# A change to a kernel

A Trainium2 kernel in raw Bass. Each change is traced through the code before it is run; then its result is given, and at the end why.

## The inputs

From the reference program:

~~~python
D_MODEL = 1024
BATCH = 1
SEQ = 256
DEPTH = 1
PLE_DIM = 256
SGU_CHUNK = 128
SGU_GROUPS = 8
SGU_WIDTH = D_MODEL
SGU_GROUP_DIM = SGU_WIDTH // SGU_GROUPS
ATT_HEADS = 16
HEAD_DIM = 64
ATT_WIDTH = ATT_HEADS * HEAD_DIM
MOBA_BLOCK = 256
MOBA_TOPK = 3
Q_CHUNK = 64
REL_BUCKETS = 32
REL_MAX_DIST = 1024
D_FF = 4 * D_MODEL
EPS = 1e-6
SPLITS = (SGU_WIDTH, SGU_WIDTH, ATT_WIDTH, ATT_WIDTH, ATT_WIDTH, D_MODEL, D_MODEL)
IN_COLS = sum(SPLITS)
_gather_blocks = jax.vmap(jax.vmap(lambda blocks, idx: blocks[idx]))
SSD_HEAD_DIM = 64
D_SSD = D_MODEL
SSD_HEADS = D_SSD // SSD_HEAD_DIM
SSD_GROUPS = 2
SSD_STATE = 128
CONV_K = 4
SSD_CHUNK = 128
CONV_CH = D_SSD + 2 * SSD_GROUPS * SSD_STATE
ATTN_HEAD_DIM = 64
D_ATTN = D_MODEL
ATTN_Q_HEADS = D_ATTN // ATTN_HEAD_DIM
ATTN_KV_HEADS = 2
Q_PER_KV = ATTN_Q_HEADS // ATTN_KV_HEADS
D_KV = ATTN_KV_HEADS * ATTN_HEAD_DIM
WINDOW = 128
ATTN_SCALE = ATTN_HEAD_DIM ** -0.5
D_MIX = D_SSD + D_ATTN
MOE_GROUPS = 8
TOP_K = 2
def setup_inputs(seed=0):
    out = dict(first_inputs(seed))
    for name, value in second_inputs(seed + 1).items():
        if name != "x":
            out[name + "_2"] = value
    return out
def setup_inputs(seed=0):
    import zlib
    import numpy as np
    out = dict(_drawn_inputs(seed))
    spreads = {}
    factors = {'ln_v_g': 3.988,
     'ln_v_b': 6.666,
     'norm_ple_g': 5.083,
     'conv_b_2': 2.727,
     'd_skip_2': 6.491,
     'ssd_norm_2': 3.778,
     'attn_sinks_2': 5.111,
     'attn_norm_2': 2.793,
     'norm_ffn_2': 4.178,
     'norm_final_2': 2.818}
    for name, (base, spread) in spreads.items():
        noise = np.random.default_rng([zlib.crc32(name.encode()), seed]).standard_normal(out[name].shape)
        drawn = base * np.exp(spread * noise) if base else spread * noise
        out[name] = __import__('jax').numpy.asarray(drawn.astype(out[name].dtype))
    for name, factor in factors.items():
        out[name] = (out[name] * factor).astype(out[name].dtype)
    return out
~~~

## The kernel

This version passes the check below. Parts that the changes do not touch are left out, as marked.

~~~python
from contextlib import ExitStack
import math
import numpy as np
import concourse.bass as bass
from concourse import mybir
F32 = mybir.dt.float32
F32R = mybir.dt.float32r
I32 = mybir.dt.int32
ALU = mybir.AluOpType
ACT = mybir.ActivationFunctionType
AX_X = mybir.AxisListType.X
P = 128
D = 1024
S = 256
MT = S // P
# ... lines 16 to 23 left out
CT = 12
TAPS = 4
NE, EG = 64, 8
FE = 512
# ... lines 28 to 33 stand in the diff
HALF = 2048
Q_SCALE = DH ** -0.5
PANELS = ([("v", 0), ("v", 1), ("u", 0), ("u", 1), ("q", 0), ("q", 1), ("k", 0), ("k", 1),
           ("va", 0), ("va", 1), ("gb", 0), ("gb", 1), ("ga", 0), ("ga", 1), ("wo", 0), ("wo", 1)]
# ... lines 38 to 59 left out
def program(nc, x_in, p_in, norm_mix_g, w_in, w_sgu, b_sgu, ln_v_g, ln_v_b, rel_bias, w_out, norm_ffn_g,
# ... lines 61 to 81 left out
    with ExitStack() as ctx:
        def sb(name, shape, dt=F32):
            return ctx.enter_context(nc.sbuf_tensor(name, shape, dt))
        def sem(name):
            return ctx.enter_context(nc.semaphore(name))
# ... lines 87 to 96 left out
        h_hi, heT, pick_r, pick_g, put, gates_seen, hT = in_turn(
# ... lines 98 to 101 left out
        hid_hi, hid_lo, t_hi, t_lo, xeT, _, h_e, y_lo, y_hi, areas = in_turn(
# ... lines 103 to 110 left out
        ident = sb("ident", [P, P])
# ... lines 112 to 118 left out
        stats = sb("stats", [P, 16])
# ... lines 120 to 130 left out
        def area(n, k=1):
            return areas[:, n:n + k, :].rearrange("p a n -> p (a n)")
# ... lines 133 to 136 left out
        xn = rows_area(9)
# ... lines 138 to 151 left out
        q2T, xraw, xc, sz = (cols_area(0), area(1, 2)[:, 0:CT * (S + TAPS - 1)].rearrange("p (c t) -> p c t", c=CT),
                             area(3, 2)[:, 0:CT * S].rearrange("p (c t) -> p c t", c=CT), rows_area(5))
        scale_row = area(6)[:, 0:S]
        xtok, xdt, y, att = rows_area(6), rows_area(7), rows_area(8), rows_area(9)
        k2T = area(4)[:, 1024:1536].rearrange("p (g t) -> p g t", g=2)
        v2 = area(4)[:, 1536:1792].rearrange("p (m c) -> p m c", m=MT)
        b_tok = area(4)[:, 1792:2048].rearrange("p (g n) -> p g n", g=2)
        dt_cols = area(3)[0:HEADS, 0:S]
        decay = area(1).rearrange("p (h l) -> p h l", h=HEADS)
        state = area(2)[:, 0:1024]
        xde = area(2)[:, 1024:2048]
# ... lines 163 to 173 stand in the diff
        marks = marks.rearrange("p (m e) -> p m e", m=MT)
        def routing(at, *dims):
            n = MT * math.prod(dims)
            letters = "abc"[:len(dims)]
            spec = f"p (m {' '.join(letters)}) -> p m {' '.join(letters)}"
            return area(3)[:, at:at + n].rearrange(spec, m=MT, **dict(zip(letters, dims)))
# ... lines 180 to 184 left out
        banks = [ctx.enter_context(nc.psum_tensor(f"bank{b}", [P, 512], F32)) for b in range(8)]
# ... lines 186 to 190 left out
        gains_loaded, out_stored = sem("gains_loaded"), sem("out_stored")
# ... lines 192 to 196 left out
        rows_turned, cols_ready, ws_turned, wsT_ready = (sem("rows_turned"), sem("cols_ready"), sem("ws_turned"),
                                                         sem("wsT_ready"))
        line_ready, line_copied, p_turned, pT_ready = sem("line_ready"), sem("line_copied"), sem("p_turned"), sem("pT_ready")
        squares, mean_ready, root_ready, rstd_ready = sem("squares"), sem("mean_ready"), sem("root_ready"), sem("rstd_ready")
# ... lines 201 to 208 stand in the diff
        merged, x_ready, hid_squared, hid_rounded, hid_ready = (sem("merged"), sem("x_ready"), sem("hid_squared"),
                                                                sem("hid_rounded"), sem("hid_ready"))
        pT_rounded = sem("pT_rounded")
        proj_done, sink_ready = sem("proj_done"), sem("sink_ready")
# ... lines 213 to 223 left out
        pair_landed = {(w, e): sem(f"{w}{e}_landed") for w in ("gate", "odd_gate", "up", "down")
                       for e in range(2)}
        picked, gathered, xe_a, xe_d = sem("picked"), sem("gathered"), sem("xe_by_scalar"), sem("xe_by_vector")
        gated, upped, silu_ready, he_ready = sem("gated"), sem("upped"), sem("silu_ready"), sem("he_ready")
        he_turned, heT_ready, put_turned, put_ready = sem("he_turned"), sem("heT_ready"), sem("put_turned"), sem("put_ready")
# ... lines 229 to 236 stand in the diff
            count = [0]
            def link(ins):
                count[0] += 1
                ins.then_inc(step, 1)
                eng.wait_ge(step, count[0])
# ... lines 242 to 259 left out
        def expert_panel(w, e, odd):
            s = {"up": 0, "down": 2, "gate": 4}[w] + e
            place = area(6 + 2 * e, 2) if w == "gate" and not odd else slots[:, s, :]
            return place.rearrange("p (k n) -> p k n", k=4 if w == "down" else 8)
# ... lines 264 to 266 left out
        X_MLP, X_PLE, X_OUT1, X_MIX2, X_MOE = 4, 8, 10, 14, 18
# ... lines 268 to 276 left out
        def _(sp):
            sp.dma_start(x[:, :, :], x_in[0].rearrange("(m p) c -> p m c", p=P)).then_inc(x_loaded, 16)
            def load_rows():
# ... lines 280 to 282 left out
                sp.dma_start(final_rows, norm_final_g.rearrange("(c p) -> c p", p=P)).then_inc(rows_loaded, 16)
                for name, (first, n) in ROWS.items():
# ... lines 285 to 293 left out
                    sp.dma_start(small_rows[first:first + n], src).then_inc(rows_loaded, 16)
            for q in range(2 * NP):
                p, (kind, j) = q // 2, PANELS[q // 2]
                k = shape(p)[0] // 2
                if q >= RAW:
                    sp.wait_ge(w_ready, q - RAW + 1)
# ... lines 300 to 303 left out
                if q == 1:
                    sp.dma_start(table[0:BUCKETS, :], rel_bias).then_inc(table_loaded, 16)
                    sp.dma_start(area(6)[0:BUCKETS + 1, 0:LINE], bucket_of_line).then_inc(bucket_loaded, 16)
                    sp.dma_start(w_s, w_sgu[0].rearrange("g t s -> t g s")).then_inc(ws_loaded, 16)
                if q == 3:
                    sp.dma_start(ln_vecs[:, 0, :], ln_v_g.to_broadcast([P, D])).then_inc(ln_loaded, 16)
                    sp.dma_start(ln_vecs[:, 1, :], ln_v_b.to_broadcast([P, D])).then_inc(ln_loaded, 16)
                if q == 11:
                    for n, v in enumerate((dt_bias, a_log, d_skip, attn_sinks)):
                        sp.dma_start(heads4[:, n, :], v.to_broadcast([P, HEADS])).then_inc(heads_loaded, 16)
                    sp.dma_start(dtw[:, :, :], columns(w_in_2, 2560, HEADS)).then_inc(dtw_loaded, 16)
            def load(w, i, pair, odd, beyond):
                weights, used = {"gate": (w_gate, gated), "up": (w_up, upped), "down": (w_down, downed)}[w]
                tokens = [None if beyond is None else tokens_of(pair, e) for e in range(2)]
                if not isinstance(i, int) or (w == "gate" and i > 1) or (w != "gate" and i > 0):
                    sp.wait_ge(used, i - 1 if w == "gate" else i)
                for e in range(2):
                    if isinstance(i, int) and (w, i) == ("gate", 0):
                        sp.wait_ge(turned, 4 * T_SSD + 4)
                    elif isinstance(i, int) and (w, i, e) == ("up", 0, 0):
                        sp.wait_ge(w_ready, 2 * NP)
                    elif isinstance(i, int) and (w, i, e) in (("up", 0, 1), ("down", 0, 0)):
                        sp.wait_ge(panel_done, NP - 1)
                    elif isinstance(i, int) and (w, i) in (("down", 0), ("gate", 1)):
                        sp.wait_ge(panel_done, NP)
                    cond = {} if beyond is None else {"cond": tokens[e] > beyond}
                    sp.dma_start(expert_panel(w, e, odd), weights[0, 2 * pair + e].rearrange("(p k) n -> p k n", p=P),
                                 **cond).then_inc(pair_landed["odd_gate" if w == "gate" and odd else w, e], 16)
# ... lines 332 to 343 stand in the diff
            sp.wait_ge(marks_done, 1)
            fullest = sp.value_load(count_i[0:1, NE:NE + 1], min_val=0, max_val=S)
            rest_of_pass(0, 0)
            with sp.If(fullest > SLOTS):
                with sp.Fori(1, PASSES) as r:
                    for w in ("gate", "up", "down"):
# ... lines 350 to 359 stand in the diff
            for made in (ident[:, :], window[:, :]):
                nc.gpsimd.memset(made, 0.0)
            for made in (upper[:, :], above[:, :], one[:, :], ones[:, :]):
                link(nc.gpsimd.memset(made, 1.0))
            nc.gpsimd.affine_select(out=ident[:, :], in_=ident[:, :], compare_op=ALU.not_equal, fill=1.0, base=0,
# ... lines 365 to 384 left out
            pool.dma_start(final_g, norm_final_g.rearrange("(a n) -> a n", a=1).to_broadcast([P, D])).then_inc(final_loaded, 16)
            pool.dma_start(p_rows, p_in[0, 0].rearrange("(m p) c -> p m c", p=P)).then_inc(p_loaded, 16)
            for half in range(2):
                at = slice(512 * half, 512 * half + 512)
                pool.wait_ge(x_ready, X_MLP + 2 * half + 2)
                if half == 0:
                    pool.wait_ge(final_loaded, 16)
# ... lines 392 to 395 left out
            for m in range(MT):
                nc.gpsimd.tensor_scalar(x[:, m, :], xg[:, m, :], stats[:, 8 + m:9 + m], 1.0, ALU.mult, ALU.mult).then_inc(x_ready, 1)
            nc.gpsimd.memset(xraw[:, :, 0:TAPS - 1], 0.0).then_inc(pads_zero, 1)
            pool.wait_ge(row_ready, 1)
            for j in range(3):
                pool.wait_ge(emptied_a, emptied("a", AT["xbc", j]))
                part = xraw[:, 4 * j:4 * j + 2, TAPS - 1:]
                nc.gpsimd.tensor_tensor(part, part, scale_row.unsqueeze(1).to_broadcast([P, 2, S]), ALU.mult).then_inc(xbc_scaled, 1)
            pool.wait_ge(y_gated, 1)
            pool.dma_start(gains[:, 0, :], norm_ffn_2.to_broadcast([P, D])).then_inc(gains_loaded, 16)
# ... lines 406 to 412 stand in the diff
            for half in range(2):
                pool.wait_ge(x_ready, X_OUT1 + 2 * half + 2)
                for m in range(MT):
                    to, row, gain = (v.rearrange(order, k=KT)[:, :, 64 * half:64 * half + 64]
                                     for v, order in ((t_all[:, m, :], "t (k p) -> t k p"), (x[:, m, :], "t (p k) -> t k p"),
                                                      (gains[:, 0, :], "t (p k) -> t k p")))
# ... lines 419 to 423 left out
        def _(act):
            link = linker(act, act_step)
            act_ = nc.scalar.activation
            def sum_squares(src, n, squared, first=0):
                for i in range(D // n):
                    part = slice(n * i, n * i + n)
                    last = act_(squared[:, 0, part], src[:, 0, part], ACT.Square,
                                accum_out=stats[:, first + i:first + i + 1])
                last.then_inc(squares, 1)
# ... lines 433 to 435 left out
            def norm(t, n_stats):
                norms[0] += 1
                act.wait_ge(mean_ready, norms[0])
                act_(stats[:, 4:4 + n_stats], stats[:, 4:4 + n_stats], ACT.Sqrt).then_inc(root_ready, 1)
# ... lines 440 to 518 left out
            act_(xn[:, 1, :], x[:, 1, :], ACT.Copy, scale=stats[:, 9:10]).then_inc(xn_a, 1)
# ... lines 520 to 528 left out
            act_(stats[:, 14:16], stats[:, 14:16], ACT.Sqrt).then_inc(v_root, 1)
# ... lines 530 to 584 left out
            act.wait_ge(x_ready, X_PLE)
# ... lines 586 to 590 left out
            act_(stats[:, 4:8], stats[:, 4:8], ACT.Sqrt).then_inc(root_ready, 2)
# ... lines 592 to 613 left out
            for j in range(3):
                act.wait_ge(conv_ready, 4 * j + 4)
                part = xc[:, 4 * j:4 * j + 4, :].rearrange("p c t -> p (c t)")
                act_(part, part, ACT.Silu).then_inc(xc_ready, 1)
# ... lines 618 to 630 left out
            for n in range(8):
                act.wait_ge(seg_ready, n + 1)
                part = decay[:, 4 * (n % 4):4 * (n % 4) + 4, :].rearrange("p h l -> p (h l)")
                act_(part, part, ACT.Exp).then_inc(decay_exp, 1)
# ... lines 635 to 645 left out
            for half in range(2):
                turn(T_FFN2, (2 * half + 1,))
                for m in range(MT):
                    part = slice(512 * half, 512 * half + 512)
                    last = act_(rows_area(2)[:, m, part], x[:, m, part], ACT.Square,
                                accum_out=stats[:, 2 * half + m:2 * half + m + 1])
            last.then_inc(squares, 1)
            norm(T_FFN2, MT)
            act.wait_ge(rstd_ready, norms[0])
            for m in range(MT):
                act.wait_ge(t_made, 3 + m)
                link(act_(t_all[:, m, :], t_all[:, m, :], ACT.Copy, scale=stats[:, 8 + m:9 + m]))
                act_(t_hi[:, m, :], t_all[:, m, :], ACT.Copy).then_inc(t_rounded, 1)
            act.wait_ge(route_max, 1)
            act_(step_exp, steps, ACT.Exp)
            act_(group_exp, from_top, ACT.Exp).then_inc(route_exp, 1)
            def gather(couple, half, bank=0):
                act.wait_ge(gathered, 4 * couple + 2 * half + 1)
# ... lines 664 to 669 stand in the diff
                    gather(couple + 1, 0)
                act.wait_ge(he_turned, i + 1)
                act_(heT[:, :, :].rearrange("p c s -> p (c s)"), banks[2][:, :], ACT.Copy).then_inc(heT_ready, 1)
                act.wait_ge(put_turned, i + 1)
                if not first:
                    act.wait_ge(ye_d, i)
                act_(gates_seen[:, :], banks[3][:, 0:S], ACT.Copy, accum_out=gate_of_slot).then_inc(gate_kept, 1)
# ... lines 677 to 684 stand in the diff
            experts(0, 0, first=True)
            experts(0, 1)
            act.wait_ge(marks_done, 1)
            fullest = act.value_load(count_i[0:1, NE:NE + 1], min_val=0, max_val=S)
            with act.Fori(1, PAIRS // 2 - 1) as j:
                experts(j, 0)
                experts(j, 1)
            experts(PAIRS // 2 - 1, 0)
            experts(PAIRS // 2 - 1, 1, last=True)
            with act.If(fullest > SLOTS):
                with act.Fori(1, PASSES) as r:
                    gather(r * (PAIRS // 2), 0)
                    gather(r * (PAIRS // 2), 1, 2)
                    with act.Fori(0, PAIRS // 2 - 1) as j:
                        experts(r * (PAIRS // 2) + j, 0)
# ... lines 700 to 708 stand in the diff
            mm, turn_tile = nc.tensor.matmul, nc.tensor.transpose
            def banks_empty(p):
                for engine, s in (("a", emptied_a), ("d", emptied_d)):
                    if emptied(engine, p):
                        pe.wait_ge(s, emptied(engine, p))
            def turn(t, places=range(4)):
                src, _ = TURNS[t]
                for b in places:
                    for k in (2 * b, 2 * b + 1):
                        for m in range(MT):
                            at = S * (k % 2) + P * m
                            last = turn_tile(turn_bank(t, b)[:, at:at + P], src[:, m, P * k:P * k + P], ident[:, :])
# ... lines 721 to 723 left out
            def product(psum, a, a_at, b, b_at, start, stop, shared=False):
                for n, (i, j) in enumerate(((0, 0), (0, 1), (1, 0))):
                    last = mm(psum, a[i][a_at], b[j][b_at], start=(start and n == 0), stop=(stop and n == 2),
                              skip_group_check=shared)
# ... lines 728 to 759 left out
            def part(kind, j, half, quarters):
# ... lines 761 to 769 left out
            def scores(n, q, k, k_tile):
# ... lines 771 to 776 left out
                mm(bank[:, S:S + P], q[r, head // 2, 0:P], k[r, k_tile, 0:P], start=True, stop=True).then_inc(scored, 1)
# ... lines 778 to 784 left out
            def values(n, v, c0):
# ... lines 786 to 789 left out
                mm(bank[:, 448:512], softT[:, b, 128:256], v[:, 1, c0:c0 + DH], start=False, stop=True).then_inc(heads_out, 1)
# ... lines 791 to 793 left out
            turn_tile(banks[4][:, NROWS:NROWS + KT], final_rows, ident[0:KT, 0:KT]).then_inc(rows_turned, 1)
# ... lines 795 to 800 left out
            pe.wait_ge(table_ones, 1)
# ... lines 802 to 851 left out
            for j in range(8):
# ... lines 853 to 870 left out
                for k in range(KT):
                    if k % 4 == 0:
                        pe.wait_ge(w_ready, 2 * p + k // 4 + 1)
                    if j == 7 and k == 4:
                        pe.wait_ge(p_kept, 4)
                        pe.wait_ge(x_ready, 2)
# ... lines 877 to 884 left out
            pe.wait_ge(x_ready, X_MLP)
# ... lines 886 to 892 left out
            pe.wait_ge(x_ready, X_MLP + 2)
# ... lines 894 to 898 left out
            pe.wait_ge(x_ready, X_PLE)
# ... lines 900 to 1023 left out
            pe.wait_ge(x_ready, X_OUT1 + 2)
# ... lines 1025 to 1027 left out
            def route(half):
                pe.wait_ge(hT_d, 4 * T_FFN2 + half + 1)
                pe.wait_ge(hT_a, 4 * T_FFN2 + half + 1)
                for m in range(MT):
                    for k in range(4 * half, 4 * half + 4):
                        last = mm(banks[m][:, 0:72], hT[:, k, P * m:P * m + P], routerw[:, k, :], start=(k == 0), stop=(k == KT - 1))
                return last
            route(0)
# ... lines 1036 to 1044 stand in the diff
            mm(ranks[:, 0:NE], above_b, marks[:, 0, :], start=True, stop=True)
            mm(ranks[:, NE:2 * NE], ones_b, marks[:, 0, :], start=True, stop=False)
            mm(ranks[:, NE:2 * NE], above_b, marks[:, 1, :], start=False, stop=True)
            mm(ranks[:, 2 * NE:3 * NE], ones_b, marks[:, 0, :], start=True, stop=False)
            mm(ranks[:, 2 * NE:3 * NE], ones_b, marks[:, 1, :], start=False, stop=True).then_inc(ranks_made, 1)
            def gather(couple, half, first_bank=0):
                for b in range(2):
                    for k in range(4 * half + 2 * b, 4 * half + 2 * b + 2):
                        for m in range(MT):
                            for t in (t_hi, t_lo):
                                last = mm(banks[first_bank + b][:, S * (k % 2):S * (k % 2) + S], t[:, m, P * k:P * k + P],
# ... lines 1056 to 1067 stand in the diff
                pe.wait_ge(xe_a, 2 * couple + 2)
                pe.wait_ge(xe_d, 2 * couple + 2)
                for w, bank, done in (("gate", banks[2], gated), ("up", banks[3], upped)):
                    if w == "up" and not first_one:
                        pe.wait_ge(put_ready, i)
                    for e in range(2):
                        if w == "gate":
                            pe.wait_ge(pair_landed["odd_gate" if odd else w, e], 16 * (couple + 1))
# ... lines 1076 to 1081 stand in the diff
                    last.then_inc(done, 1)
                if not first_one:
                    pe.wait_ge(ye_a, 2 * i)
                    pe.wait_ge(ye_d, i)
                if odd and not last_one:
# ... lines 1087 to 1093 stand in the diff
                last.then_inc(he_turned, 1)
                pe.wait_ge(picked_g, couple + 1)
                for m in range(MT):
                    last = turn_tile(banks[3][:, P * m:P * m + P], pick_g[:, m, 2 * odd:2 * odd + 2, :].rearrange("p e s -> p (e s)"),
                                     ident[:, :])
                last.then_inc(put_turned, 1)
                if odd and not last_one:
                    pe.wait_ge(xe_a, 2 * couple + 3)
# ... lines 1102 to 1121 stand in the diff
                pe.wait_ge(marks_done, 1)
                gather(first, 1, 2)
                experts(first, 0, first_one=True)
                experts(first, 1)
            def rest_of_pass(first):
                with pe.Fori(1, PAIRS // 2 - 1) as j:
                    experts(first + j, 0)
                    experts(first + j, 1)
# ... lines 1130 to 1152 stand in the diff
            tt, ts, stt = nc.vector.tensor_tensor, nc.vector.tensor_scalar, nc.vector.scalar_tensor_tensor
            copy, recip = nc.vector.tensor_copy, nc.vector.reciprocal
            norms = [0]
            def sum_squares(src, n, squared, first=1):
                for i in range(D // n):
                    part = slice(n * i, n * i + n)
                    last = nc.vector.tensor_tensor_reduce(squared[:, 1, part], src[:, 1, part], src[:, 1, part], 1.0, 0.0,
                                                          ALU.mult, ALU.add, stats[:, first + i:first + i + 1])
                link(last)
            def rstd(n_stats, width, in_halves=False):
                norms[0] += 1
                dve.wait_ge(squares, norms[0])
                if in_halves:
                    link(tt(stats[:, 0:n_stats], stats[:, 0:n_stats], stats[:, n_stats:2 * n_stats], ALU.add))
                ts(stats[:, 4:4 + n_stats], stats[:, 0:n_stats], 1.0 / width, EPS, ALU.mult, ALU.add).then_inc(mean_ready, 1)
                dve.wait_ge(root_ready, norms[0])
                recip(stats[:, 8:8 + n_stats], stats[:, 4:4 + n_stats]).then_inc(rstd_ready, 1)
                dve.wait_ge(rstd_ready, norms[0])
# ... lines 1171 to 1194 left out
            def hidden(j, next_split):
                dve.wait_ge(emptied_a, emptied("a", AT["ff1", j]))
                for b in range(2):
                    part = hid[:, 1024 * (j % 2) + 512 * b:1024 * (j % 2) + 512 * b + 512]
                    tt(part, part, part, ALU.mult).then_inc(hid_squared, 1)
                split_panel(next_split)
                for b in range(2):
                    part = hid[:, 1024 * (j % 2) + 512 * b:1024 * (j % 2) + 512 * b + 512]
# ... lines 1203 to 1205 left out
                    tt(rest, part, rounded, ALU.subtract).then_inc(hid_ready, 1)
# ... lines 1207 to 1229 left out
            def head_scores(n):
# ... lines 1231 to 1236 left out
                if n < HEADS:
                    tt(soft[:, b, 0:S], bank[:, 0:S], mask, ALU.add)
                    tt(soft[:, b, S:384], bank[:, S:384], own, ALU.add).then_inc(scores_taken, 1)
                else:
                    stt(soft[:, b, 0:S], bank[:, 0:S], mix_scale[:, 1:2], mask, ALU.mult, ALU.add)
                    stt(soft[:, b, S:384], bank[:, S:384], mix_scale[:, 0:1], own, ALU.mult, ALU.add).then_inc(scores_taken, 1)
# ... lines 1243 to 1259 left out
            nc.vector.memset(table[BUCKETS:BUCKETS + 1, :], 1.0).then_inc(table_ones, 1)
# ... lines 1261 to 1263 left out
            ts(xn[:, 0, :], x[:, 0, :], stats[:, 8:9], None, ALU.mult).then_inc(xn_d, 1)
            dve.wait_ge(rows_turned, 1)
            copy(cols[:, :], banks[4][:, 0:NROWS + KT]).then_inc(cols_ready, 1)
# ... lines 1267 to 1274 left out
            copy(soft[0:HEADS, :, :].rearrange("p a b -> p (a b)")[:, 0:LINE], banks[5][0:HEADS, :]).then_inc(line_copied, 1)
            dve.wait_ge(ws_turned, 1)
            copy(w_sT[:, 0:4, :].rearrange("p g t -> p (g t)"), banks[6][:, :])
            copy(w_sT[:, 4:8, :].rearrange("p g t -> p (g t)"), banks[7][:, :]).then_inc(wsT_ready, 1)
# ... lines 1279 to 1287 left out
            ts(stats[:, 14:16], stats[:, 14:16], 1.0 / D, EPS, ALU.mult, ALU.add).then_inc(v_mean, 1)
# ... lines 1289 to 1293 left out
            for m in range(MT):
                vm = v_rows[:, m, :]
                link(stt(vm, vm, stats[:, 14 + m:15 + m], ln_vecs[:, 0, :], ALU.mult, ALU.mult))
                tt(vm, vm, ln_vecs[:, 1, :], ALU.add).then_inc(v_normed, 1)
# ... lines 1298 to 1316 left out
            def merge(half):
# ... lines 1318 to 1323 left out
                tt(yb[:, :, at], yb[:, :, at], u_rows[:, :, at], ALU.add).then_inc(merged, 1)
# ... lines 1325 to 1357 left out
            def add_mlp(half):
                dve.wait_ge(panel_done, AT["ff2", 6 + half] + 1)
                for m in range(MT):
                    part = x[:, m, 512 * half:512 * half + 512]
                    stt(part, banks[4 + 2 * m + half][:, :], ffn_scale[:, m:m + 1], part, ALU.mult, ALU.add).then_inc(x_ready, 1)
# ... lines 1363 to 1369 left out
            dve.wait_ge(x_ready, X_MLP)
# ... lines 1371 to 1375 left out
            def add_ple(half):
# ... lines 1377 to 1379 left out
                for m in range(MT):
                    dve.wait_ge(emptied_a, emptied("a", AT["pg", half]) - 1 + m)
                    link(tt(gate_rows[:, m, at], gate_rows[:, m, at], p_proj[:, m, at], ALU.mult))
                    tt(x[:, m, at], x[:, m, at], gate_rows[:, m, at], ALU.add).then_inc(x_ready, 1)
# ... lines 1384 to 1390 left out
            dve.wait_ge(x_ready, X_PLE)
# ... lines 1392 to 1396 left out
            dve.wait_ge(squares, norms[0])
# ... lines 1398 to 1400 left out
            ts(stats[:, 6:8], stats[:, 6:8], 1.0 / D, EPS, ALU.mult, ALU.add).then_inc(mean_ready, 2)
# ... lines 1402 to 1407 left out
            copy(scale_row, banks[5][:, 0:S]).then_inc(row_ready, 1)
# ... lines 1409 to 1419 left out
            stt(dts[:, 1], dts[:, 0], -1.0, dts[:, 0], ALU.mult, ALU.max).then_inc(dt_in, 1)
# ... lines 1421 to 1423 left out
            ts(dts[:, 3], dts[:, 2], 1.0, None, ALU.add).then_inc(dt_in, 1)
# ... lines 1425 to 1468 left out
            for b in (0, 2):
                dve.wait_ge(x_turned, b + 1)
                copy(xtok[:, b // 2, 0:512], banks[b][:, :]).then_inc(xtok_d, 1)
# ... lines 1472 to 1502 left out
            def decays(n):
                m, q = n // 4, n % 4
                dve.wait_ge(decay_exp, n + 1)
                part = decay[:, 4 * q:4 * q + 4, :]
                tt(part, part, cbm[:, m, q // 2:q // 2 + 1, :].to_broadcast([P, 4, P]), ALU.mult).then_inc(decay_ready, 1)
            for m in range(MT):
# ... lines 1509 to 1516 left out
                for half in range(2):
                    part = y[:, m, 512 * half:512 * half + 512]
# ... lines 1519 to 1536 left out
            for m in range(MT):
                for g in range(SSD_G):
                    part = y[:, m, 512 * g:512 * g + 512]
# ... lines 1540 to 1543 left out
            dve.wait_ge(x_ready, X_OUT1)
            for half in range(2):
                dve.wait_ge(panel_done, NP - 1 + half)
                for m in range(MT):
                    part = x[:, m, 512 * half:512 * half + 512]
                    tt(part, banks[4 + 2 * m + half][:, :], part, ALU.add).then_inc(x_ready, 1)
# ... lines 1550 to 1583 left out
            def finish_routing():
                link(nc.vector.tensor_reduce(gate_sum[:, 0, :], ranks[:, 2 * NE:3 * NE], AX_X, ALU.max))
                copy(count_i[:, 0:NE], ranks[:, 2 * NE:3 * NE])
                copy(count_i[:, NE:NE + 1], gate_sum[:, 0, :]).then_inc(marks_done, 1)
# ... lines 1588 to 1602 left out
            def choose(couple, at_pair, first=False):
                if not first:
                    dve.wait_ge(gathered, 4 * couple)
                    dve.wait_ge(picked_g, couple)
                at = bass.ds(at_pair * 4, 4)
                tt(pick_r[:, :, :, :], slots4, place[:, :, at].unsqueeze(3).to_broadcast([P, MT, 4, SLOTS]), ALU.is_equal).then_inc(picked, 1)
            def choose_gates(couple, at_pair):
                at = bass.ds(at_pair * 4, 4)
                dve.wait_ge(picked, couple + 1)
                tt(pick_g[:, :, :, :], pick, one_hot[:, 3][:, :, at].unsqueeze(3).to_broadcast([P, MT, 4, SLOTS]), ALU.mult).then_inc(picked_g, 1)
            def gather(couple, half, bank=1):
                dve.wait_ge(gathered, 4 * couple + 2 * half + 2)
                copy(xeT[:, 4 * half + 2:4 * half + 4].rearrange("p k o s -> p (k o s)"), banks[bank][:, :]).then_inc(xe_d, 1)
            def experts(couple, at_pair, odd, first=False, last=False):
                i = 2 * couple + odd
                if not odd and not last:
                    choose(couple + 1, at_pair + 1)
                dve.wait_ge(silu_ready, i + 1)
                dve.wait_ge(upped, i + 1)
                tt(h_e[:, :], banks[3][:, :], h_e[:, :], ALU.mult).then_inc(he_ready, 1)
                if odd and not last:
                    gather(couple + 1, 0)
                    gather(couple + 1, 1)
                    dve.wait_ge(put_turned, i + 1)
                    choose_gates(couple + 1, at_pair + 1)
                dve.wait_ge(gate_kept, i + 1)
# ... lines 1629 to 1639 stand in the diff
            gather(0, 0)
            gather(0, 1, 3)
            choose_gates(0, 0)
            experts(0, 0, 0, first=True)
            experts(0, 0, 1)
            fullest = dve.value_load(count_i[0:1, NE:NE + 1], min_val=0, max_val=S)
            with dve.Fori(1, PAIRS // 2 - 1) as j:
                experts(j, j, 0)
                experts(j, j, 1)
            experts(PAIRS // 2 - 1, PAIRS // 2 - 1, 0, last=True)
            experts(PAIRS // 2 - 1, PAIRS // 2 - 1, 1, last=True)
            with dve.If(fullest > SLOTS):
                for r in range(1, PASSES):
                    couples = PAIRS // 2
                    ts(place, place, -float(SLOTS), None, ALU.add).then_inc(moved, 1)
                    dve.wait_ge(moved, r)
# ... lines 1656 to 1658 left out
                    choose_gates(r * couples, 0)
                    with dve.Fori(0, couples - 1) as j:
                        experts(r * couples + j, j, 0)
# ... lines 1662 to 1676 stand in the diff
        'attn_norm_2', 'w_out_2', 'norm_ffn_2', 'w_router_group_2', 'w_router_expert_2', 'w_gate_2', 'w_up_2',
        'w_down_2', 'norm_final_2']
def bucket_line():
    distance = np.arange(LINE) - (P - 1)
# ... lines 1681 to 1684 left out
    line = np.zeros((BUCKETS + 1, LINE), np.float32)
# ... lines 1686 to 1701 left out
~~~

## The check

Each version is built for the chip and then run in the instruction-level simulator with its race detector on. The run must end, and the outputs must be finite and agree with the reference within bounds. A version can fail by a data race, a semaphore race, a deadlock, NaN or inf, wrong values, a read of memory that it has not written, or a refusal by the build. The simulator fills memory that was never written with NaN and refuses most reads of bytes that still belong to an earlier tile.

## Change 1, to the kernel above

~~~diff
--- before.py
+++ after.py
@@ -28,6 +28,7 @@
 SLOTS = 64
 PAIRS = NE // 2
 PASSES = S // SLOTS
+EARLY = 20
 EPS = 1e-6
 MASKED = -1e30
 RAW = 3
@@ -163,11 +164,10 @@
         cbm = sb("cbm_all", [P, 512])[:, :].rearrange("p (m g l) -> p m g l", m=MT, g=2)
         dts = dts_all[:, :].rearrange("p (n m h) -> p n m h", n=16, m=MT)
         t_all = rows_area(1)
-        zeros = area(4)[:, 0:256].bitcast(mybir.dt.bfloat16)
         gains = rows_area(5)
         routerw = area(4)[:, 512:512 + KT * (EG + NE)].rearrange("p (k n) -> p k n", k=KT)
         pick = pick_r[:, :, :, :].bitcast(F32)
-        gate_of_slot = stats[:, 0:1]
+        gate_of_slot = stats[:, 12:13]
         logits = area(3)[:, 0:144].rearrange("p (m e) -> p m e", m=MT)
         one_hot = area(3)[:, 1100:1100 + 768].rearrange("p (n m e) -> p n m e", n=6, m=MT)
         marks, above_b, ones_b = (area(3)[:, 1100 + 128 * n:1100 + 128 * n + 64].bitcast(mybir.dt.bfloat16) for n in range(3))
@@ -201,8 +201,7 @@
         xn_a, xn_d, turned, hT_a, hT_d = sem("xn_by_scalar"), sem("xn_by_vector"), sem("turned"), sem("hT_by_scalar"), sem("hT_by_vector")
         v_mean, v_root, v_normed = sem("v_mean"), sem("v_root"), sem("v_normed")
         xg_ready = sem("xg_ready")
-        table_ones, final_loaded, zeros_made, picked_g, moved = (sem("table_ones"), sem("final_loaded"), sem("zeros_made"),
-                                                                 sem("picked_g"), sem("moved"))
+        table_ones, final_loaded, picked_g, moved = (sem("table_ones"), sem("final_loaded"), sem("picked_g"), sem("moved"))
         sgu_mixed, ya_ready = sem("sgu_mixed"), sem("ya_ready")
         scored, scores_taken, peak_ready, probs_ready = sem("scored"), sem("scores_taken"), sem("peak_ready"), sem("probs_ready")
         probs_turned, softT_ready, heads_out, heads_kept = sem("probs_turned"), sem("softT_ready"), sem("heads_out"), sem("heads_kept")
@@ -229,8 +228,10 @@
         gate_kept, flags_made = sem("gate_kept"), sem("flags_made")
         mix_gain, p_kept, row_made, row_ready, xbc_scaled = (sem("mix_gain"), sem("p_kept"), sem("row_made"), sem("row_ready"),
                                                              sem("xbc_scaled"))
-        downed, ye_a, ye_d, scattered, y_summed = sem("downed"), sem("ye_by_scalar"), sem("ye_by_vector"), sem("scattered"), sem("y_summed")
+        downed, ye_a, ye_d, scattered = sem("downed"), sem("ye_by_scalar"), sem("ye_by_vector"), sem("scattered")
         out_ready = sem("out_ready")
+        last_landed = {w: sem(f"last_{w}_rest_landed") for w in ("up", "down")}
+        half_downed, half_rounded, half_scattered = sem("half_downed"), sem("half_rounded"), sem("half_scattered")
         def col(name, k):
             return cols[:, ROWS[name][0] + k:ROWS[name][0] + k + 1]
         def linker(eng, step):
@@ -332,12 +333,32 @@
             def tokens_of(pair, e):
                 return sp.value_load(count_i[0:1, bass.ds(2 * pair + e, 1)], min_val=0, max_val=S)
             def rest_of_pass(first, beyond):
-                with sp.Fori(0, PAIRS // 2 - 1) as j:
+                def next_load(w, i):
+                    load(w, first + i, i, i % 2, beyond)
+                with sp.Fori(0, EARLY // 2) as j:
                     for n in (0, 1):
                         for w, ahead in (("gate", 2), ("up", 1), ("down", 1)):
                             load(w, 2 * j + n + ahead + first, 2 * j + n + ahead, (n + ahead) % 2, beyond)
-                for w in ("up", "down"):
-                    load(w, first + PAIRS - 1, PAIRS - 1, 1, beyond)
+                for i in (EARLY + 1, EARLY + 2):
+                    next_load("up", i)
+                    next_load("gate", i + 1)
+                    next_load("down", i)
+                next_load("up", EARLY + 3)
+                next_load("down", EARLY + 3)
+                for i in range(EARLY + 4, PAIRS - 1):
+                    next_load("gate", i)
+                    next_load("up", i)
+                    next_load("down", i)
+                next_load("gate", PAIRS - 1)
+                for w, weights, used in (("up", w_up, upped), ("down", w_down, downed)):
+                    tokens = [tokens_of(PAIRS - 1, e) for e in range(2)]
+                    sp.wait_ge(used, first + PAIRS - 1)
+                    k = 2 if w == "down" else 4
+                    for half in range(2):
+                        for e in range(2):
+                            source = weights[0, 2 * (PAIRS - 1) + e].rearrange("(p k) n -> p k n", p=P)
+                            sp.dma_start(expert_panel(w, e, 1)[:, k * half:k * half + k, :], source[:, k * half:k * half + k, :],
+                                         cond=tokens[e] > beyond).then_inc(last_landed[w] if half else pair_landed[w, e], 16)
             for w in ("gate", "up", "down"):
                 load(w, 0, 0, 0, None)
             load("gate", 1, 1, 1, None)
@@ -350,10 +371,11 @@
                         load(w, r * PAIRS, 0, 0, r * SLOTS)
                     load("gate", r * PAIRS + 1, 1, 1, r * SLOTS)
                     rest_of_pass(r * PAIRS, r * SLOTS)
-            for m in range(MT):
-                sp.wait_ge(out_ready, m + 1)
-                sp.dma_start(out[0, P * m:P * m + P, :], xn[:, m, :]).then_inc(out_stored, 16)
-            sp.wait_ge(out_stored, 16 * MT)
+            for n in range(2 * MT):
+                m, part = n // 2, slice(512 * (n % 2), 512 * (n % 2) + 512)
+                sp.wait_ge(out_ready, n + 1)
+                sp.dma_start(out[0, P * m:P * m + P, part], xn[:, m, part]).then_inc(out_stored, 16)
+            sp.wait_ge(out_stored, 32 * MT)
         @block.gpsimd
         def _(pool):
             link = linker(pool, pool_step)
@@ -406,7 +428,6 @@
             pool.dma_start(gains[:, 1, :], norm_final.rearrange("(a n) -> a n", a=1).to_broadcast([P, D])).then_inc(gains_loaded, 16)
             pool.dma_start(routerw[:, :, 0:EG], columns(w_router_group, 0, EG)).then_inc(router_loaded, 16)
             pool.dma_start(routerw[:, :, EG:], columns(w_router_expert, 0, NE)).then_inc(router_loaded, 16)
-            nc.gpsimd.memset(area(4)[:, 0:256], 0.0).then_inc(zeros_made, 1)
             nc.gpsimd.tensor_copy(above_b, above[:, :]).then_inc(flags_made, 1)
             nc.gpsimd.tensor_copy(ones_b, ones[:, :]).then_inc(flags_made, 1)
             pool.wait_ge(gains_loaded, 32)
@@ -664,6 +685,7 @@
                 act_(xeT[:, 4 * half:4 * half + 2].rearrange("p k o s -> p (k o s)"), banks[bank][:, :], ACT.Copy).then_inc(xe_a, 1)
             def experts(couple, odd, first=False, last=False):
                 i = 2 * couple + odd
+                closing = odd and last
                 act.wait_ge(gated, i + 1)
                 act_(h_e[:, :], banks[2][:, :], ACT.Silu).then_inc(silu_ready, 1)
                 if odd and not last:
@@ -677,8 +699,11 @@
                 if odd and not last:
                     gather(couple + 1, 1)
                 act.wait_ge(gate_kept, i + 1)
-                act.wait_ge(downed, i + 1)
                 for half in range(2):
+                    if closing and half == 0:
+                        act.wait_ge(half_downed, couple + 1)
+                    else:
+                        act.wait_ge(downed, i + 1)
                     act_(y_hi[:, 512 * half:512 * half + 512], banks[half][:, :], ACT.Copy, scale=gate_of_slot).then_inc(ye_a, 1)
             gather(0, 0)
             gather(0, 1, 2)
@@ -700,9 +725,13 @@
                         experts(r * (PAIRS // 2) + j, 1)
                     experts(r * (PAIRS // 2) + (PAIRS // 2 - 1), 0)
                     experts(r * (PAIRS // 2) + (PAIRS // 2 - 1), 1, last=True)
+                act.wait_ge(scattered, PAIRS * PASSES)
             load_roots()
-            act.wait_ge(x_ready, X_MOE)
-            sum_squares(x, D, xn)
+            act.wait_ge(half_scattered, 1)
+            for m in range(MT):
+                act_(xn[:, m, 0:512], banks[4 + 2 * m][:, :], ACT.Square, accum_out=stats[:, m:m + 1])
+            act.wait_ge(scattered, PAIRS)
+            act_(xn[:, 0, 512:], banks[5][:, :], ACT.Square, accum_out=stats[:, 2:3]).then_inc(squares, 1)
             norm(None, MT)
         @block.tensor
         def _(pe):
@@ -1036,9 +1065,8 @@
             pe.wait_ge(x_ready, X_MIX2)
             turn(T_FFN2, (2, 3))
             route(1).then_inc(routed, 1)
-            pe.wait_ge(zeros_made, 1)
             for b in range(4):
-                mm(banks[4 + b][:, :], zeros[:, 0:P], zeros, start=True, stop=False)
+                mm(banks[4 + b][:, :], ident[:, :], x[:, b // 2, 512 * (b % 2):512 * (b % 2) + 512], start=True, stop=False)
             pe.wait_ge(marks_ready, 1)
             pe.wait_ge(flags_made, 2)
             ranks = banks[3]
@@ -1056,12 +1084,28 @@
                                           pick_r[:, m, :, :].rearrange("p e s -> p (e s)"),
                                           start=(m == 0 and t is t_hi), stop=(m == 1 and t is t_lo))
                     last.then_inc(gathered, 1)
-            def scatter(i):
+            reopened = [False]
+            def scatter_half(half, m, closing=False):
+                for y in (y_hi, y_lo):
+                    last = mm(banks[4 + 2 * m + half][:, :], put[:, m, :], y[:, 512 * half:512 * half + 512],
+                              start=False, stop=closing and y is y_lo, skip_group_check=reopened[0])
+                return last
+            def scatter():
                 for m in range(MT):
                     for half in range(2):
-                        for y in (y_hi, y_lo):
-                            last = mm(banks[4 + 2 * m + half][:, :], put[:, m, :], y[:, 512 * half:512 * half + 512],
-                                      start=False, stop=False)
+                        last = scatter_half(half, m)
+                last.then_inc(scattered, 1)
+            def last_scatter(final):
+                pe.wait_ge(put_ready, 2 * final + 2)
+                pe.wait_ge(ye_a, 4 * final + 3)
+                pe.wait_ge(half_rounded, final + 1)
+                for m in range(MT):
+                    last = scatter_half(0, m, True)
+                last.then_inc(half_scattered, 1)
+                pe.wait_ge(ye_a, 4 * final + 4)
+                pe.wait_ge(ye_d, 2 * final + 2)
+                for m in range(MT):
+                    last = scatter_half(1, m, True)
                 last.then_inc(scattered, 1)
             def experts(couple, odd, first_one=False, last_one=False):
                 i = 2 * couple + odd
@@ -1076,6 +1120,8 @@
                         else:
                             pe.wait_ge(pair_landed[w, e], 16 * (i + 1))
                     for k in range(KT):
+                        if w == "up" and last_one and k == 4:
+                            pe.wait_ge(last_landed[w], 2 * (couple + 1))
                         for e in range(2):
                             last = mm(bank[SLOTS * e:SLOTS * e + SLOTS, :], xeT[:, k, odd, SLOTS * e:SLOTS * e + SLOTS],
                                       expert_panel(w, e, odd)[:, k, :], start=(k == 0), stop=(k == KT - 1))
@@ -1087,7 +1133,7 @@
                     pe.wait_ge(picked, couple + 2)
                     gather(couple + 1, 0)
                 if not odd and not first_one:
-                    scatter(i - 1)
+                    scatter()
                 pe.wait_ge(he_ready, i + 1)
                 for c in range(4):
                     last = turn_tile(banks[2][:, P * c:P * c + P], h_e[:, :].rearrange("s (p c) -> s c p", c=4)[:, c, :], ident[:, :])
@@ -1102,20 +1148,35 @@
                     pe.wait_ge(xe_d, 2 * couple + 3)
                     gather(couple + 1, 1)
                 if odd:
-                    scatter(i - 1)
+                    scatter()
                 pe.wait_ge(heT_ready, i + 1)
                 if odd and not last_one:
                     pe.wait_ge(xe_a, 2 * couple + 4)
                     pe.wait_ge(xe_d, 2 * couple + 4)
                 for e in range(2):
                     pe.wait_ge(pair_landed["down", e], 16 * (i + 1))
-                for c in range(4):
+                def down(c, half):
+                    for e in range(2):
+                        last = mm(banks[half][SLOTS * e:SLOTS * e + SLOTS, :], heT[:, c, SLOTS * e:SLOTS * e + SLOTS],
+                                  expert_panel("down", e, odd)[:, c, 512 * half:512 * half + 512],
+                                  start=(c == 0), stop=(c == 3))
+                    return last
+                for c in range(2):
                     for half in range(2):
-                        for e in range(2):
-                            last = mm(banks[half][SLOTS * e:SLOTS * e + SLOTS, :], heT[:, c, SLOTS * e:SLOTS * e + SLOTS],
-                                      expert_panel("down", e, odd)[:, c, 512 * half:512 * half + 512],
-                                      start=(c == 0), stop=(c == 3))
-                last.then_inc(downed, 1)
+                        down(c, half)
+                if odd and last_one:
+                    pe.wait_ge(last_landed["down"], 2 * (couple + 1))
+                    for half in range(2):
+                        down(2, half)
+                        if half == 0:
+                            down(3, 0).then_inc(half_downed, PAIRS // 2)
+                        else:
+                            down(3, 1).then_inc(downed, 1)
+                else:
+                    for half in range(2):
+                        down(2, half)
+                    down(3, 0)
+                    down(3, 1).then_inc(downed, 1)
             def start_pass(first):
                 pe.wait_ge(picked, first + 1)
                 gather(first, 0)
@@ -1130,23 +1191,18 @@
                 final = first + (PAIRS // 2 - 1)
                 experts(final, 0)
                 experts(final, 1, last_one=True)
-                pe.wait_ge(put_ready, 2 * final + 2)
-                pe.wait_ge(ye_a, 4 * final + 4)
-                pe.wait_ge(ye_d, 2 * final + 2)
-                scatter(2 * final + 1)
+                last_scatter(final)
             pe.wait_ge(t_rounded, MT)
             pe.wait_ge(t_ready, MT)
             start_pass(0)
             pe.wait_ge(marks_done, 1)
             fullest = pe.value_load(count_i[0:1, NE:NE + 1], min_val=0, max_val=S)
             rest_of_pass(0)
+            reopened[0] = True
             with pe.If(fullest > SLOTS):
                 with pe.Fori(1, PASSES) as r:
                     start_pass(r * (PAIRS // 2))
                     rest_of_pass(r * (PAIRS // 2))
-            for b in range(4):
-                last = mm(banks[4 + b][:, :], zeros[:, 0:P], zeros, start=False, stop=True)
-            last.then_inc(y_summed, 1)
         @block.vector
         def _(dve):
             link = linker(dve, dve_step)
@@ -1629,11 +1685,12 @@
                 if not first:
                     dve.wait_ge(scattered, i)
                 ts(put[:, :, :].rearrange("p m t -> p (m t)"), banks[3][:, 0:S], 0.0, None, ALU.is_gt).then_inc(put_ready, 1)
-                dve.wait_ge(downed, i + 1)
                 for half in range(2):
                     dve.wait_ge(ye_a, 2 * i + half + 1)
                     last_part = stt(y_lo[:, 512 * half:512 * half + 512], banks[half][:, :], gate_of_slot,
                                     y_hi[:, 512 * half:512 * half + 512].bitcast(F32), ALU.mult, ALU.subtract)
+                    if odd and last and half == 0:
+                        last_part.then_inc(half_rounded, PAIRS // 2)
                 last_part.then_inc(ye_d, 1)
             choose(0, 0, True)
             finish_routing()
@@ -1662,15 +1719,15 @@
                         experts(r * couples + j, j, 1)
                     experts(r * couples + couples - 1, couples - 1, 0, last=True)
                     experts(r * couples + couples - 1, couples - 1, 1, last=True)
-            dve.wait_ge(y_summed, 1)
-            for b in range(4):
-                part = x[:, b // 2, 512 * (b % 2):512 * (b % 2) + 512]
-                tt(part, banks[4 + b][:, :], part, ALU.add).then_inc(x_ready, 1)
-            dve.wait_ge(x_ready, X_MOE)
-            sum_squares(x, D, xn)
-            rstd(MT, D)
-            for m in range(MT):
-                stt(xn[:, m, :], x[:, m, :], stats[:, 8 + m:9 + m], gains[:, 1, :], ALU.mult, ALU.mult).then_inc(out_ready, 1)
+                dve.wait_ge(scattered, PAIRS * PASSES)
+            dve.wait_ge(scattered, PAIRS)
+            link(copy(xn[:, 1, 512:], banks[7][:, :]))
+            link(nc.vector.tensor_tensor_reduce(area(8)[:, 0:512], xn[:, 1, 512:], xn[:, 1, 512:], 1.0, 0.0, ALU.mult, ALU.add,
+                                                stats[:, 3:4]))
+            rstd(MT, D, in_halves=True)
+            for n in range(2 * MT):
+                m, part = n // 2, slice(512 * (n % 2), 512 * (n % 2) + 512)
+                stt(xn[:, m, part], banks[4 + n][:, :], stats[:, 8 + m:9 + m], gains[:, 1, part], ALU.mult, ALU.mult).then_inc(out_ready, 1)
 _INS = ['x', 'p', 'norm_mix_g', 'w_in', 'w_sgu_spatial', 'b_sgu_spatial', 'ln_v_g', 'ln_v_b', 'rel_bias', 'w_out',
         'norm_ffn_g', 'w_ff1', 'w_ff2', 'norm_ple_g', 'w_ple_gate', 'w_ple_proj', 'norm_final_g', 'norm_mix_2',
         'w_in_2', 'conv_w_2', 'conv_b_2', 'dt_bias_2', 'a_log_2', 'd_skip_2', 'ssd_norm_2', 'attn_sinks_2',
~~~

### Trace

1. Hunks in order.
   - `EARLY = 20` is added.
   - `zeros` is dropped and `gate_of_slot` moves from stats column 0 to column 12.
   - Semaphores: `zeros_made` and `y_summed` go. `last_landed` (two), `half_downed`, `half_rounded` and `half_scattered` come, a net of +3.
   - SP: `rest_of_pass` gets a shorter loop, an unrolled tail, and pair 31's up and down panels in two halves each. The output leaves in four stores.
   - Pool: the memset of `area(4)[:, 0:256]` goes.
   - ACT: the closing pair waits on `half_downed`; final squares come from banks 4, 6 and 5.
   - PE: banks 4-7 are seeded with `ident` times `x`; scatter is split; a mid-`up` wait is added; `down` is reordered; the closing zero matmuls go.
   - DVE: `downed` wait removed, `half_rounded` added, final norm reads banks 7 and 4-7.

2. SP schedule. `Fori(0, 10)`: j=0 gives gate 2,3 and up/down 1,2; j=9 gives gate 20,21 and up/down 19,20. The tail gives up 21, gate 22, down 21; up 22, gate 23, down 22; up 23, down 23; then gate, up, down for 24..30; gate 31; split up and down 31. Every index occurs once. Parity is `i % 2`, as the loop's `(n + ahead) % 2`.

3. Can this order deadlock? Gate 24 is issued after `down` 23, which waits `downed` 23, the end of pair 22. Pair 23 needs gate 23, up 23 and down 23, all issued by then. Gate 24 waits `gated` 23, so pair 22's gate read is over. Gate 31 follows down 30 (`downed` 30) and waits `gated` 30. No wait needs a load queued behind it. The special cases in `load` concern i of 0 and 1 only; for a loop value of `first`, `not isinstance(i, int)` keeps the wait.

4. Split loads. Up: `k = 4`, planes 0:4 and 4:8 of eight. Down: `k = 2`, planes 0:2 and 2:4 of four. Source and destination shapes match. The first halves bring `pair_landed[w, e]` to 16·32 = 512, which PE awaits as `16 * (i + 1)`. The second halves of e=0 and e=1 share `last_landed[w]`, total 32 per pass. PE waits `2 * (couple + 1)` = 32 at couple 15 and 64 at couple 31. The Trainium skill's DMA page warns that in-flight DMAs sharing a semaphore make partial counts meaningless; here the wait is for the full sum of both, and the preceding pass was fully awaited. Up waits at k == 4 and down before c = 2, which are the first planes of the later halves.

5. Are the panels free before the half loads? `sp.wait_ge(used, first + PAIRS - 1)` asks `upped` or `downed` ≥ 31, the last read of pair 30. The next pass asks for 32, whose increment follows the `last_landed` wait on PE. Closed.

6. The unrolled tail holds thirty ordinary `load` calls, each with two `value_load`s. How the builder assigns registers is not in the printed lines. The old body held six such `load` calls beside the tail. This remains a residual build risk, not a finding.

7. Seed of banks 4-7. `mm(banks[4 + b][:, :], ident[:, :], x[:, b // 2, ...], start=True, stop=False)` gives bank 4+b the block m = b//2, half = b%2, the same mapping as `banks[4 + 2 * m + half]`. Who wrote x and who last read those banks? DVE's `tt(part, banks[4 + 2 * m + half], part, ALU.add)` raises `x_ready` from 10 to 14, and PE waits `X_MIX2` = 14 before this. That orders both the x data and the bank reads. The dropped `zeros_made` came from Pool, which has no PSUM port, and guarded only the zeros. Operands are 128×128 stationary and 128×512 moving, one bank. The start clears the bits of that bank, and the full 512 columns on 128 partitions are written, so later `start=False` writes add.

8. Accumulation groups. The loop's scatters use `stop=False`. In `last_scatter`, `closing and y is y_lo` is true on the second matmul for each m: banks 4 and 6 close, then 5 and 7. In later passes `reopened[0]` is True, so `skip_group_check` is set; stop does not change the bits, so the sum continues. x enters the sum once only.

9. Scatter counts. `scatter()` runs in pairs 1..31, giving 31, and `last_scatter` gives 32. DVE's `wait_ge(scattered, i)` for pair 32 of an overflow pass then holds only after both halves. `4 * final + 3` = 63 is `ye_a` for half 0 of pair 31; 64 is half 1. `half_rounded` is raised by 16 and awaited at `final + 1` = 16; at final 31, 32. `ye_d` is 32. The increments of 16 on compute instructions resemble `then_inc(mean_ready, 2)`, which already exceeds one.

10. The closing down product. c = 0,1 run on both banks, then bank 0's c = 2,3 with `half_downed` += 16, then bank 1's. ACT waits 16 and reads bank 0 while PE writes bank 1: different banks. Could ACT overwrite `y_hi` still being read by pair 30's scatter? That scatter is issued before the down matmuls, and the Trainium skill's TensorE page states that matmuls complete in program order, so `half_downed` covers it. ACT's half 1 waits `downed` 32.

11. DVE without `downed`. It waits `ye_a` 2i+half+1, which ACT raises after waiting for the matching product, so the order is transitive. While DVE reads bank 0, ACT may read bank 1; DVE reads bank 1 only after ACT's read of it. For y_lo, DVE has also waited `scattered` ≥ i before `put`. Normal pairs: ACT waits `downed` i+1 before either half.

12. `gate_of_slot` in column 12. ACT's new squares write columns 0 and 1 possibly while DVE still uses the gate in its last `stt`. Would that collide? Not with column 12. Printed norm uses are 0-3, 4-7, 8-11 and 14-15. The body of `load_roots()` is left out, so its operands cannot be confirmed.

13. Final squares on ACT. After `half_scattered` ≥ 1, banks 4 and 6 are read while PE writes 5 and 7. After `scattered` ≥ 32, ACT reads bank 5 and DVE reads bank 7. No bank is shared. In overflow, both engines first wait 32·4 = 128 inside their `If`, so `half_scattered` ≥ 1 cannot admit an early read there.

14. Do xn and `area(8)` still hold live panels? Even gate panels take areas 6..9; the last is pair 30, read before `gated` 31. Pair 31's gate lies in `slots`. PE's increments come later in its order, so the writes are ordered. `gains` is in area 5, untouched. ACT writes xn row block 0 whole and row block 1's first half; DVE writes row block 1's second half. Disjoint.

15. Sums. Column 0 = bank 4, column 1 = bank 6, column 2 = bank 5, column 3 = bank 7. `rstd(..., in_halves=True)` adds 0:2 and 2:4, giving m=0 from banks 4+5 and m=1 from 6+7. DVE's copy and reduce are both in `link`, so its same-engine reads are waited for. `squares` is raised once, as the removed `sum_squares` did on ACT, so `norms[0]` agrees.

16. Output. `stt` takes one PSUM tensor (`banks[4 + n]`), one SBUF tensor and a column scalar: legal on VectorE. ACT's reads of 4-6 and xn writes are behind `squares`. n = 2m+half matches rows and columns of `out`. Four stores add 64 = `32 * MT`, and each waits `out_ready` n+1.

17. Weighing. The riskiest new access is ACT reading bank 0 and banks 4 and 6 while PE still works on their neighbours. It is closed by `then_inc(half_downed, PAIRS // 2)` on the last bank-0 matmul and by `half_scattered` on the last bank-6 matmul. Counts, mappings and buffer lifetimes all agree. What remains is unseen: the scratch of `load_roots` and register use of the unrolled loads. The forecast is that this version passes.

Verdict before the run: it passes the check (chance of passing: 84 in 100).

### Result

The version passed the check. It also gave the right result on a Trainium2 chip.

## Why change 1 passed

A near version failed with a data race:

~~~text
RaceCondition: Single-core race (core 0)
WRITE(stats) without proper synchronization with prior op READ(stats) which is DVE instruction #915, but this WRITE is only synchronized with DVE instructions through #914.
[cut]
~~~

From that version to this one:

~~~diff
--- before.py
+++ after.py
@@ -168,5 +168,5 @@
         routerw = area(4)[:, 512:512 + KT * (EG + NE)].rearrange("p (k n) -> p k n", k=KT)
         pick = pick_r[:, :, :, :].bitcast(F32)
-        gate_of_slot = stats[:, 0:1]
+        gate_of_slot = stats[:, 12:13]
         logits = area(3)[:, 0:144].rearrange("p (m e) -> p m e", m=MT)
         one_hot = area(3)[:, 1100:1100 + 768].rearrange("p (n m e) -> p n m e", n=6, m=MT)
@@ -1085,8 +1085,9 @@
                                           start=(m == 0 and t is t_hi), stop=(m == 1 and t is t_lo))
                     last.then_inc(gathered, 1)
-            def scatter_half(half, m):
+            reopened = [False]
+            def scatter_half(half, m, closing=False):
                 for y in (y_hi, y_lo):
                     last = mm(banks[4 + 2 * m + half][:, :], put[:, m, :], y[:, 512 * half:512 * half + 512],
-                              start=False, stop=False, skip_group_check=True)
+                              start=False, stop=closing and y is y_lo, skip_group_check=reopened[0])
                 return last
             def scatter():
@@ -1100,10 +1101,10 @@
                 pe.wait_ge(half_rounded, final + 1)
                 for m in range(MT):
-                    last = scatter_half(0, m)
+                    last = scatter_half(0, m, True)
                 last.then_inc(half_scattered, 1)
                 pe.wait_ge(ye_a, 4 * final + 4)
                 pe.wait_ge(ye_d, 2 * final + 2)
                 for m in range(MT):
-                    last = scatter_half(1, m)
+                    last = scatter_half(1, m, True)
                 last.then_inc(scattered, 1)
             def experts(couple, odd, first_one=False, last_one=False):
@@ -1198,4 +1199,5 @@
             fullest = pe.value_load(count_i[0:1, NE:NE + 1], min_val=0, max_val=S)
             rest_of_pass(0)
+            reopened[0] = True
             with pe.If(fullest > SLOTS):
                 with pe.Fori(1, PASSES) as r:
~~~

The easiest place to break is `stats`. ACT leaves its wait on `half_scattered` while DVE may still run the closing pair's second `stt`, which reads `gate_of_slot`. PE raises `half_scattered` after waiting for `half_rounded`, and that is incremented only by DVE's half 0 `stt`. Nothing orders ACT's `accum_out=stats[:, m:m + 1]`, column 0 at m = 0, behind the half 1 `stt`.

The near version had `gate_of_slot = stats[:, 0:1]`. Its message reports a write of `stats` ordered with DVE only through #914 while #915 still reads. The pair is likely ACT's first square, with #914 and #915 the half 0 and half 1 `stt`. The line `gate_of_slot = stats[:, 12:13]` puts the gate where the squares, columns 0 to 2, do not write. Column 3 is written by DVE itself.

Before the change, column 0 was safe. ACT waited `x_ready` for `X_MOE`, raised by DVE additions that follow `y_summed`, and the last scatter before that waited for `ye_d`.

The deciding rule, from the code and message: a wait on an increment that a compute instruction carries covers that instruction and the compute that precedes it on its engine, not what that engine issues after it, and half 1 comes later.

The trace in hindsight. Step 12 decided it: it asked whether the squares could meet the gate in the last `stt` and closed it with column 12. It did not spell out why ACT can arrive early, namely that `half_rounded` covers half 0 only. Step 17 ranked the PSUM bank reads as riskiest, although the near version's race lay in `stats`. Step 6 left register use in the unrolled loads open, and step 12 the left-out body of `load_roots`; the passing run shows that neither breaks the check or the chip run.

To carry over. When a consumer's wait is moved to a semaphore raised after only half of another engine's work, check every small shared buffer, such as a per-partition scalar column, that the other half still reads.
